# Interleaving of the latent input projections at the start of a layer, and moving the residual's gain and bias into the FFN weight phase

A Trainium2 kernel in Tile, reviewed for correctness before it was run.

## The reference

~~~python
import math
import jax, jax.numpy as jnp
from jax import lax
import numpy as np
D_MODEL = 1024
BATCH = 1
SEQ = 1024
DEPTH = 2
N_MIXERS = 4
GROUP_W = D_MODEL // N_MIXERS
D_MIX = N_MIXERS * GROUP_W
MLA_HEADS = 4
MLA_V_DIM = GROUP_W // MLA_HEADS
MLA_NOPE_DIM = MLA_V_DIM // 2
MLA_ROPE_DIM = MLA_V_DIM // 4
MLA_Q_LORA = GROUP_W
MLA_KV_LORA = GROUP_W // 2
ATTN_BLOCK = 128
SSD_HEADS = 4
SSD_HEAD_DIM = GROUP_W // SSD_HEADS
SSD_INNER = SSD_HEADS * SSD_HEAD_DIM
SSD_GROUPS = 2
SSD_STATE = 128
SSD_XBC = SSD_INNER + 2 * SSD_GROUPS * SSD_STATE
SSD_CONV = 4
SSD_CHUNK = 128
RET_HEADS = 4
RET_HEAD_DIM = GROUP_W // RET_HEADS
RET_CHUNK = 128
LRU_WIDTH = GROUP_W
LRU_BLOCKS = 4
LRU_BLOCK_DIM = LRU_WIDTH // LRU_BLOCKS
LRU_CONV = 4
LRU_C = 8.0
D_FF = ((8 * D_MODEL + 3 * 256 - 1) // (3 * 256)) * 256
ROPE_THETA = 10000.0
NORM_EPS = 1e-5
ALPHA = (2.0 * DEPTH) ** 0.25
BETA = (8.0 * DEPTH) ** -0.25
N_IN = (MLA_Q_LORA + MLA_KV_LORA + MLA_ROPE_DIM + SSD_INNER + SSD_XBC + SSD_HEADS
        + 4 * GROUP_W + 2 * LRU_WIDTH)
F32 = jnp.float32
kernel_name = "hybrid_mla_ssd_retention_rglru_block"
def _in_splits():
    widths = [MLA_Q_LORA, MLA_KV_LORA, MLA_ROPE_DIM,
              SSD_INNER, SSD_XBC, SSD_HEADS,
              GROUP_W, GROUP_W, GROUP_W, GROUP_W,
              LRU_WIDTH, LRU_WIDTH]
    return [int(v) for v in np.cumsum(widths)[:-1]]
def layernorm(x, g, b):
    xf = x.astype(F32)
    mu = jnp.mean(xf, -1, keepdims=True)
    var = jnp.mean(jnp.square(xf - mu), -1, keepdims=True)
    return ((xf - mu) * lax.rsqrt(var + NORM_EPS) * g + b).astype(x.dtype)
def rmsnorm(x, g):
    xf = x.astype(F32)
    return (xf * lax.rsqrt(jnp.mean(jnp.square(xf), -1, keepdims=True) + NORM_EPS) * g).astype(x.dtype)
def rope(x, positions):
    d = x.shape[-1]
    inv = ROPE_THETA ** (-jnp.arange(0, d, 2, dtype=F32) / d)
    ang = positions.astype(F32)[..., None] * inv
    cos = jnp.cos(ang)[:, :, None, :].astype(x.dtype)
    sin = jnp.sin(ang)[:, :, None, :].astype(x.dtype)
    x1, x2 = x[..., : d // 2], x[..., d // 2:]
    return jnp.concatenate([x1 * cos - x2 * sin, x1 * sin + x2 * cos], -1)
def causal_dwconv(x, w, b):
    k, c = w.shape
    y = lax.conv_general_dilated(x, w[:, None, :], window_strides=(1,), padding=[(k - 1, 0)],
                                 dimension_numbers=("NWC", "WIO", "NWC"), feature_group_count=c)
    return y + b
def mla_mixer(cq, ckv, kr, positions, g_q, w_uq, g_kv, w_ukv):
    b, s, _ = cq.shape
    dqk = MLA_NOPE_DIM + MLA_ROPE_DIM
    q = (rmsnorm(cq, g_q) @ w_uq).reshape(b, s, MLA_HEADS, dqk)
    q = jnp.concatenate([q[..., :MLA_NOPE_DIM], rope(q[..., MLA_NOPE_DIM:], positions)], -1)
    kv = (rmsnorm(ckv, g_kv) @ w_ukv).reshape(b, s, MLA_HEADS, MLA_NOPE_DIM + MLA_V_DIM)
    k_rope = jnp.broadcast_to(rope(kr[:, :, None, :], positions), (b, s, MLA_HEADS, MLA_ROPE_DIM))
    k = jnp.concatenate([kv[..., :MLA_NOPE_DIM], k_rope], -1)
    v = kv[..., MLA_NOPE_DIM:]
    scale = dqk ** -0.5
    nb = s // ATTN_BLOCK
    q_blocks = q.reshape(b, nb, ATTN_BLOCK, MLA_HEADS, dqk).transpose(1, 0, 2, 3, 4)
    k_pos = jnp.arange(s)
    def block(args):
        qb, i = args
        q_pos = i * ATTN_BLOCK + jnp.arange(ATTN_BLOCK)
        sc = jnp.einsum("bqhd,bkhd->bhqk", qb, k, preferred_element_type=F32) * scale
        sc = jnp.where(k_pos[None, :] <= q_pos[:, None], sc, -jnp.inf)
        p = jax.nn.softmax(sc, axis=-1).astype(v.dtype)
        return jnp.einsum("bhqk,bkhd->bqhd", p, v)
    o = lax.map(block, (q_blocks, jnp.arange(nb)))
    return o.transpose(1, 0, 2, 3, 4).reshape(b, s, MLA_HEADS * MLA_V_DIM)
def ssd_chunked(x, a, bm, cm):
    b, s, h, p = x.shape
    n = bm.shape[-1]
    c, l = s // SSD_CHUNK, SSD_CHUNK
    x = x.reshape(b, c, l, h, p)
    bm = bm.reshape(b, c, l, h, n)
    cm = cm.reshape(b, c, l, h, n)
    a_cs = jnp.cumsum(a.reshape(b, c, l, h).transpose(0, 3, 1, 2), -1)
    tril = jnp.tril(jnp.ones((l, l), dtype=bool))
    seg = jnp.exp(jnp.where(tril, a_cs[..., :, None] - a_cs[..., None, :], -jnp.inf))
    y_diag = jnp.einsum("bclhn,bcshn,bhcls,bcshp->bclhp", cm, bm, seg, x)
    decay_to_end = jnp.exp(a_cs[..., -1:] - a_cs)
    chunk_states = jnp.einsum("bclhn,bhcl,bclhp->bchpn", bm, decay_to_end, x)
    chunk_decay = jnp.exp(a_cs[..., -1])
    def step(state, inp):
        st, dec = inp
        return state * dec[..., None, None] + st, state
    _, prev = lax.scan(step, jnp.zeros((b, h, p, n), F32),
                       (chunk_states.transpose(1, 0, 2, 3, 4), chunk_decay.transpose(2, 0, 1)))
    prev = prev.transpose(1, 0, 2, 3, 4)
    y_off = jnp.einsum("bclhn,bchpn,bhcl->bclhp", cm, prev, jnp.exp(a_cs))
    return (y_diag + y_off).reshape(b, s, h, p)
def ssd_mixer(z, xbc, dt_raw, conv_w, conv_b, dt_bias, a_log, d_skip, norm_g):
    b, s, _ = z.shape
    xbc = jax.nn.silu(causal_dwconv(xbc, conv_w, conv_b)).astype(F32)
    gn = SSD_GROUPS * SSD_STATE
    rep = SSD_HEADS // SSD_GROUPS
    xs = xbc[..., :SSD_INNER].reshape(b, s, SSD_HEADS, SSD_HEAD_DIM)
    bm = jnp.repeat(xbc[..., SSD_INNER:SSD_INNER + gn].reshape(b, s, SSD_GROUPS, SSD_STATE), rep, axis=2)
    cm = jnp.repeat(xbc[..., SSD_INNER + gn:].reshape(b, s, SSD_GROUPS, SSD_STATE), rep, axis=2)
    dt = jax.nn.softplus(dt_raw.astype(F32) + dt_bias.astype(F32))
    a = -jnp.exp(a_log.astype(F32))
    y = ssd_chunked(xs * dt[..., None], dt * a, bm, cm) + xs * d_skip.astype(F32)[:, None]
    y = y.reshape(b, s, SSD_INNER) * jax.nn.silu(z.astype(F32))
    return rmsnorm(y, norm_g.astype(F32)).astype(z.dtype)
def retention_mixer(q, k, v, g, positions, gn_g, gn_b):
    b, s, _ = q.shape
    H, d, l = RET_HEADS, RET_HEAD_DIM, RET_CHUNK
    c = s // l
    q = rope(q.reshape(b, s, H, d), positions).astype(F32)
    k = rope(k.reshape(b, s, H, d), positions).astype(F32) * (d ** -0.5)
    v = v.reshape(b, s, H, d).astype(F32)
    log_gamma = jnp.log1p(-(2.0 ** (-5.0 - jnp.arange(H, dtype=F32))))
    idx = jnp.arange(l, dtype=F32)
    rel = idx[:, None] - idx[None, :]
    intra = jnp.where(rel >= 0, jnp.exp(log_gamma[:, None, None] * jnp.maximum(rel, 0.0)), 0.0)
    q_dec = jnp.exp(log_gamma[None, :] * (idx[:, None] + 1.0))[None, :, :, None]
    k_dec = jnp.exp(log_gamma[None, :] * (l - 1.0 - idx[:, None]))[None, :, :, None]
    c_dec = jnp.exp(log_gamma * l)[None, :, None, None]
    def to_chunks(t):
        return t.reshape(b, c, l, H, d).transpose(1, 0, 2, 3, 4)
    def step(state, inp):
        qc, kc, vc = inp
        sc = jnp.einsum("bihd,bjhd->bhij", qc, kc) * intra
        o = jnp.einsum("bhij,bjhe->bihe", sc, vc) + jnp.einsum("bihd,bhde->bihe", qc, state) * q_dec
        state = state * c_dec + jnp.einsum("bjhd,bjhe->bhde", kc * k_dec, vc)
        return state, o
    _, o = lax.scan(step, jnp.zeros((b, H, d, d), F32), (to_chunks(q), to_chunks(k), to_chunks(v)))
    o = o.transpose(1, 0, 2, 3, 4).reshape(b, s, H, d)
    mu = jnp.mean(o, -1, keepdims=True)
    var = jnp.mean(jnp.square(o - mu), -1, keepdims=True)
    o = ((o - mu) * lax.rsqrt(var + NORM_EPS)).reshape(b, s, H * d) * gn_g + gn_b
    return (jax.nn.silu(g.astype(F32)) * o).astype(g.dtype)
def _linear_recurrence_combine(left, right):
    a1, b1 = left
    a2, b2 = right
    return a1 * a2, a2 * b1 + b2
def rglru_mixer(xb, gb, conv_w, conv_b, w_a, b_a, w_x, b_x, a_param):
    b, s, _ = xb.shape
    u = causal_dwconv(xb, conv_w, conv_b).astype(F32)
    ub = u.reshape(b, s, LRU_BLOCKS, LRU_BLOCK_DIM)
    r = jax.nn.sigmoid(jnp.einsum("bsgi,gij->bsgj", ub, w_a.astype(F32)).reshape(b, s, LRU_WIDTH) + b_a)
    i = jax.nn.sigmoid(jnp.einsum("bsgi,gij->bsgj", ub, w_x.astype(F32)).reshape(b, s, LRU_WIDTH) + b_x)
    log_a = -LRU_C * r * jax.nn.softplus(-a_param.astype(F32))
    a = jnp.exp(log_a)
    inp = jnp.sqrt(-jnp.expm1(2.0 * log_a)) * (i * u)
    _, h = lax.associative_scan(_linear_recurrence_combine, (a, inp), axis=1)
    return (h * jax.nn.gelu(gb.astype(F32))).astype(xb.dtype)
def swiglu(x, w_in, w_out):
    gu = x @ w_in
    return (jax.nn.silu(gu[..., :D_FF]) * gu[..., D_FF:]) @ w_out
def setup_inputs(seed: int = 0) -> dict:
    key = jax.random.key(seed)
    ks = iter(jax.random.split(key, 40))
    L = DEPTH
    def nrm(shape, scale):
        return jax.random.normal(next(ks), shape, F32) * scale
    def gain(shape):
        return 1.0 + nrm(shape, 0.02)
    x = jax.random.normal(next(ks), (BATCH, SEQ, D_MODEL), F32)
    positions = jnp.broadcast_to(jnp.arange(SEQ, dtype=jnp.int32)[None, :], (BATCH, SEQ))
    w_in = nrm((L, D_MODEL, N_IN), D_MODEL ** -0.5)
    mla_g_q = gain((L, MLA_Q_LORA))
    mla_w_uq = nrm((L, MLA_Q_LORA, MLA_HEADS * (MLA_NOPE_DIM + MLA_ROPE_DIM)), MLA_Q_LORA ** -0.5)
    mla_g_kv = gain((L, MLA_KV_LORA))
    mla_w_ukv = nrm((L, MLA_KV_LORA, MLA_HEADS * (MLA_NOPE_DIM + MLA_V_DIM)), MLA_KV_LORA ** -0.5)
    ssd_conv_w = nrm((L, SSD_CONV, SSD_XBC), SSD_CONV ** -0.5)
    ssd_conv_b = nrm((L, SSD_XBC), 0.02)
    u = jax.random.uniform(next(ks), (L, SSD_HEADS), F32)
    dt0 = jnp.exp(u * (math.log(0.1) - math.log(0.001)) + math.log(0.001))
    ssd_dt_bias = dt0 + jnp.log(-jnp.expm1(-dt0))
    ssd_a_log = jnp.log(jax.random.uniform(next(ks), (L, SSD_HEADS), F32, 1.0, 16.0))
    ssd_d = gain((L, SSD_HEADS))
    ssd_norm_g = gain((L, SSD_INNER))
    ret_gn_g = gain((L, GROUP_W))
    ret_gn_b = nrm((L, GROUP_W), 0.02)
    lru_conv_w = nrm((L, LRU_CONV, LRU_WIDTH), LRU_CONV ** -0.5)
    lru_conv_b = nrm((L, LRU_WIDTH), 0.02)
    lru_w_a = nrm((L, LRU_BLOCKS, LRU_BLOCK_DIM, LRU_BLOCK_DIM), LRU_BLOCK_DIM ** -0.5)
    lru_b_a = nrm((L, LRU_WIDTH), 0.02)
    lru_w_x = nrm((L, LRU_BLOCKS, LRU_BLOCK_DIM, LRU_BLOCK_DIM), LRU_BLOCK_DIM ** -0.5)
    lru_b_x = nrm((L, LRU_WIDTH), 0.02)
    a_c = jax.random.uniform(next(ks), (L, LRU_WIDTH), F32, 0.9, 0.999)
    a_s = a_c ** (1.0 / LRU_C)
    lru_a_param = jnp.log(a_s) - jnp.log1p(-a_s)
    w_out = nrm((L, D_MIX, D_MODEL), BETA * D_MIX ** -0.5)
    ln1_g = gain((L, D_MODEL))
    ln1_b = nrm((L, D_MODEL), 0.02)
    w_ffn_in = nrm((L, D_MODEL, 2 * D_FF), D_MODEL ** -0.5)
    w_ffn_out = nrm((L, D_FF, D_MODEL), BETA * D_FF ** -0.5)
    ln2_g = gain((L, D_MODEL))
    ln2_b = nrm((L, D_MODEL), 0.02)
    return {"x": x, "positions": positions, "w_in": w_in,
            "mla_g_q": mla_g_q, "mla_w_uq": mla_w_uq, "mla_g_kv": mla_g_kv, "mla_w_ukv": mla_w_ukv,
            "ssd_conv_w": ssd_conv_w, "ssd_conv_b": ssd_conv_b, "ssd_dt_bias": ssd_dt_bias,
            "ssd_a_log": ssd_a_log, "ssd_d": ssd_d, "ssd_norm_g": ssd_norm_g,
            "ret_gn_g": ret_gn_g, "ret_gn_b": ret_gn_b,
            "lru_conv_w": lru_conv_w, "lru_conv_b": lru_conv_b, "lru_w_a": lru_w_a, "lru_b_a": lru_b_a,
            "lru_w_x": lru_w_x, "lru_b_x": lru_b_x, "lru_a_param": lru_a_param,
            "w_out": w_out, "ln1_g": ln1_g, "ln1_b": ln1_b,
            "w_ffn_in": w_ffn_in, "w_ffn_out": w_ffn_out, "ln2_g": ln2_g, "ln2_b": ln2_b}
def reference(x, positions, w_in, mla_g_q, mla_w_uq, mla_g_kv, mla_w_ukv,
              ssd_conv_w, ssd_conv_b, ssd_dt_bias, ssd_a_log, ssd_d, ssd_norm_g,
              ret_gn_g, ret_gn_b,
              lru_conv_w, lru_conv_b, lru_w_a, lru_b_a, lru_w_x, lru_b_x, lru_a_param,
              w_out, ln1_g, ln1_b, w_ffn_in, w_ffn_out, ln2_g, ln2_b):
    splits = _in_splits()
    for l in range(DEPTH):
        h = x @ w_in[l]
        cq, ckv, kr, z, xbc, dt_raw, rq, rk, rv, rg, lx, lg = jnp.split(h, splits, axis=-1)
        y_a = mla_mixer(cq, ckv, kr, positions, mla_g_q[l], mla_w_uq[l], mla_g_kv[l], mla_w_ukv[l])
        y_b = ssd_mixer(z, xbc, dt_raw, ssd_conv_w[l], ssd_conv_b[l], ssd_dt_bias[l], ssd_a_log[l],
                        ssd_d[l], ssd_norm_g[l])
        y_c = retention_mixer(rq, rk, rv, rg, positions, ret_gn_g[l], ret_gn_b[l])
        y_d = rglru_mixer(lx, lg, lru_conv_w[l], lru_conv_b[l], lru_w_a[l], lru_b_a[l],
                          lru_w_x[l], lru_b_x[l], lru_a_param[l])
        mix = jnp.concatenate([y_a, y_b, y_c, y_d], axis=-1) @ w_out[l]
        x = layernorm(ALPHA * x + mix, ln1_g[l], ln1_b[l])
        x = layernorm(ALPHA * x + swiglu(x, w_ffn_in[l], w_ffn_out[l]), ln2_g[l], ln2_b[l])
    return x
_drawn_inputs = setup_inputs
def setup_inputs(seed=0):
    import zlib
    import numpy as np
    out = dict(_drawn_inputs(seed))
    spreads = {}
    factors = {'mla_g_q': 8.0,
     'mla_g_kv': 8.0,
     'ssd_conv_b': 8.0,
     'ssd_d': 8.0,
     'ssd_norm_g': 8.0,
     'ret_gn_g': 8.0,
     'ret_gn_b': 8.0,
     'lru_conv_b': 3.183,
     'lru_b_a': 64.0,
     'lru_b_x': 36.099}
    for name, (base, spread) in spreads.items():
        noise = np.random.default_rng([zlib.crc32(name.encode()), seed]).standard_normal(out[name].shape)
        drawn = base * np.exp(spread * noise) if base else spread * noise
        out[name] = __import__('jax').numpy.asarray(drawn.astype(out[name].dtype))
    for name, factor in factors.items():
        out[name] = (out[name] * factor).astype(out[name].dtype)
    return out
~~~

## The kernel before

This version passed the check below.

Parts that the change does not touch are left out, as marked.

~~~python
import math
from contextlib import ExitStack
import numpy as np
import concourse.bass as bass
import concourse.tile as tile
from concourse import mybir
from concourse._compat import with_exitstack
F32 = mybir.dt.float32
F32R = mybir.dt.float32r
BF16 = mybir.dt.bfloat16
I32 = mybir.dt.int32
AF = mybir.ActivationFunctionType
ALU = mybir.AluOpType
AX = mybir.AxisListType
DM = 1024
S = 1024
DEPTH = 2
DFF = 2816
NF = DFF // 128
NP = NF // 2
KT = DM // 128
NT = S // 128
EPS = 1e-5
ALPHA = (2.0 * DEPTH) ** 0.25
GELU_A = math.sqrt(0.044715)
GELU_C = math.sqrt(2.0 / math.pi)
LAG = 2
WO = (0, 3, 1, 2)
C_ID, C_TRI, C_NEG, C_RM, C_DQ, C_BM, C_KD, C_CD, C_SEL, C_BO, C_ROT, C_ONE, C_PI, NCON = (
    0, 128, 256, 384, 896, 1152, 1280, 1284, 1286, 1414, 1416, 1420, 1421, 1422)
P_LW, P_LB, P_BA, P_BX, P_AP, P_XW, P_XB, P_GQ, P_GKV, P_NG, P_GNG, P_GNB, P_DS, P_DTB, P_AL, P_LG, P_LO, NPAR = (
    0, 8, 10, 12, 14, 16, 40, 46, 48, 49, 51, 53, 55, 57, 61, 65, 73, 81)
IN_TILES = ["cq0", "cq1", "ckv", "lx0", "lx1", "xs0", "xs1", "B0", "B1", "C0", "C1",
            "rk0", "rk1", "rq0", "rq1", "rv0", "rv1", "lg0", "lg1", "z0", "z1", "rg0", "rg1"]
IN_START = {"cq": 0, "ckv": 256, "z": 400, "xs": 656, "B": 912, "C": 1168,
# ... lines 36 to 72 left out
def trunk(ctx, tc, xT, xtok, pos, w_in, w_kd, w_att, w_lru, w_out, w_f1, w_f2, par, ln, con, out, dbg=None, depth=DEPTH, stop=None):
    nc = tc.nc
    V, A, G, PE = nc.vector, nc.scalar, nc.gpsimd, nc.tensor
    cp = ctx.enter_context(tc.tile_pool(name="cp", bufs=1))
    xp = ctx.enter_context(tc.tile_pool(name="xp", bufs=1))
    wp = ctx.enter_context(tc.tile_pool(name="wp", bufs=1))
    tp = ctx.enter_context(tc.tile_pool(name="tp", bufs=1))
    sp = ctx.enter_context(tc.tile_pool(name="sp", bufs=2))
    pp = ctx.enter_context(tc.tile_pool(name="pp", bufs=1, space=bass.MemoryType.PSUM))
    dp = ctx.enter_context(tc.tile_pool(name="dp", bufs=1, space=bass.MemoryType.DRAM))
    def T(name, dt=F32):
        return tp.tile([128, 1024], dt, name=name, tag="T", bufs=12)
    def Pt(name, dt=F32):
        return tp.tile([128, 1024], dt, name=name, tag="P", bufs=4)
    def H(name, dt=F32):
        return tp.tile([128, 512], dt, name=name, tag="H", bufs=11)
    def small(name, n, dt=F32, bufs=1):
        return sp.tile([128, n], dt, name=name, bufs=bufs)
    def bankA():
        return pp.tile([128, 512], F32, name="pa", tag="A", bufs=2)
    def bankO():
        return pp.tile([128, 512], F32, name="po", tag="O", bufs=2)
    def bankB():
        return pp.tile([128, 512], F32, name="pb", tag="B", bufs=4)
# ... lines 97 to 111 left out
    def dump(name, ap, sl=None):
        if dbg is not None and name in dbg:
            d = dbg[name]
            nc.sync.dma_start(out=d if sl is None else d[sl], in_=ap)
    def mm(out, l, r, start, stop, more=False):
        PE.matmul(out=out, lhsT=l, rhs=r, start=start, stop=stop, **({"skip_group_check": True} if more else {}))
    cst = cp.tile([128, NCON], F32, name="cst")
# ... lines 119 to 121 left out
    identb = cp.tile([128, 128], BF16, name="identb")
    negb = cp.tile([128, 128], BF16, name="negb")
    sel = cp.tile([128, 128], F32R, name="sel")
    def load_constants():
        nc.sync.dma_start(out=cst, in_=con)
        V.tensor_copy(out=identb, in_=ident)
        V.tensor_copy(out=negb, in_=cst[:, C_NEG:C_NEG + 128])
        V.tensor_copy(out=sel, in_=cst[:, C_SEL:C_SEL + 128])
    mhalf = cp.tile([128, 8], F32, name="mhalf")
    V.memset(mhalf, -0.5)
    xh = xp.tile([128, KT, S], F32R, name="xh")
    xl = xp.tile([128, KT, S], F32R, name="xl")
    tab_d = dp.tile([128, S], F32, name="tab_d")
    x1_d = dp.tile([NT, 128, DM], F32, name="x1_d")
    x2_d = dp.tile([NT, 128, DM], F32, name="x2_d")
    ha_d = dp.tile([7, 4, 128, NP, 128], F32, name="ha_d")
    wt_d = dp.tile([NF, 128, DM], F32, name="wt_d")
# ... lines 139 to 141 left out
    def wtile(name, part, kind, dt=F32R):
        return wp.tile([128, 1024], dt, name=name, tag=kind + part, bufs=2 if kind == "v" else 3)
    def wpair(name, kind=None):
        if kind is None:
            kind = kinds.pop(0)
            kinds.append(kind)
        return [wtile(name, part, kind) for part in "hl"]
    def load_w(src, eng=V, kind=None, between=None):
        raw = wp.tile([128, 1024], F32, name="raw", tag="raw", bufs=4)
        hi, lo = wpair("w", kind)
        for c in (slice(0, 256), slice(256, 1024)) if between else (slice(0, 1024),):
            nc.sync.dma_start(out=raw[:, c], in_=src[:, c])
            A.copy(out=hi[:, c], in_=raw[:, c])
            sub_f32(lo[:, c], raw[:, c], hi[:, c], V if c.stop == 256 else eng)
            if between and c.stop == 256:
                between()
        return hi, lo
# ... lines 159 to 190 left out
    pending = []
    def flush(n=0):
        while len(pending) > n:
            pending.pop(0)()
# ... lines 195 to 199 left out
    HALF = [slice(0, 512), slice(512, 1024)]
    ahead = {}
    def fm_steps(src, evac, key):
# ... lines 203 to 205 left out
        def pieces(hf):
            box = []
            def piece(n):
                if not w:
                    load()
                if n == 0:
                    box.append(bankA())
                product(box[0], w[0], w[1], HALF[hf], range(2 * n, 2 * n + 2))
            return step([lambda n=n: piece(n) for n in range(4)] + [lambda: evac(hf, HALF[hf], box[0])])
        return [pieces(0), pieces(1), load]
    def step(parts):
# ... lines 217 to 220 left out
        return f
    def run(*lists):
        for l in lists:
            for f in l:
                f()
    def merge(core, filler, cost=None):
# ... lines 227 to 229 left out
        for f, w in zip(core, cost):
            f()
            at_ += w
            while j < m and (j + 1) * sum(cost) <= at_ * m:
                filler[j]()
                j += 1
        run(filler[j:])
    def row(ap, c):
        return ap[:, c:c + 1]
    def rope_rows():
# ... lines 240 to 257 left out
        ts(ang, ang, cst[:, c + 3:c + 4], None, ALU.mult, None)
        nc.sync.dma_start(out=tab_d, in_=ang)
    def table(out, rows):
        for b, i in enumerate(rows):
# ... lines 262 to 266 left out
    def load_x(hf, ks):
        for k in ks:
            raw = T("x0")
            for j in (slice(0, 1), slice(1, 2)) if hf == k == 0 else (slice(0, 2),):
                r2 = raw.rearrange("p (k c) -> p k c", k=2)[:, j]
                nc.sync.dma_start(out=r2, in_=xT[hf, k].rearrange("p (k c) -> p k c", k=2)[:, j])
                h2 = xh[:, 2 * k + j.start:2 * k + j.stop, HALF[hf]]
                A.copy(out=h2, in_=r2)
                sub_f32(xl[:, 2 * k + j.start:2 * k + j.stop, HALF[hf]], r2, h2)
    for L in range(depth):
        pr = sp.tile([128, NPAR], F32, name="pr")
        hp = sp.tile([128, NPAR], F32, name="hp")
        def load_params():
            nc.sync.dma_start(out=pr, in_=par[L])
            ts(hp, pr, 0.5, None, ALU.mult, None)
        it = {n: i for i, n in enumerate(IN_TILES)}
        def in_steps(n, evac):
            return fm_steps(w_in[L, it[n]], evac, (L, n))
        def raw_steps(n, box, after=None, pool=Pt, half=None):
            def ev(hf, c, ps):
                if hf == 0:
                    box.append(pool("r_" + n))
                A.copy(out=box[0][:, c], in_=ps)
                if half is not None:
                    half(box[0], c)
            st = in_steps(n, ev)
            if after is None:
                return st[:2]
            return [st[0], step(st[1].parts + [lambda: after(box[0])])]
        cqh, cql, sq, st = [], [], [], []
        for i in range(2):
            h_, l_, s_ = T("cqh", F32R), T("cql", F32R), Pt("cqs")
            def ev(hf, c, ps, i=i, h_=h_, l_=l_, s_=s_):
                act(s_[:, c], ps, AF.Square)
                act(h_[:, c], ps, AF.Identity, scale=row(pr, P_GQ + i))
                stt(l_[:, c], ps, row(pr, P_GQ + i), h_[:, c].bitcast(F32), ALU.mult, ALU.subtract)
            st.append(in_steps(f"cq{i}", ev))
            cqh.append(h_), cql.append(l_), sq.append(s_)
        kinds[:] = ["v"]
        if L == 0:
            st[0][2](lambda: load_x(0, (0,)))
            load_x(0, (1, 2))
            st[1][2]()
            load_x(0, (3,))
            load_params()
            load_x(1, range(4))
            load_constants()
        else:
            st[0][2]()
            load_params()
        st[0][0]()
        if L == 0:
            rope_rows()
        flush(2)
        st[1][0]()
        flush()
        st[0][1]()
        st[1][1]()
        tt(sq[0], sq[0], sq[1], ALU.add, G)
        ckr, cks = T("ckr"), Pt("cks")
        def ev(hf, c, ps):
            act(cks[:, c], ps, AF.Square)
            act(ckr[:, c], ps, AF.Identity, scale=row(pr, P_GKV))
        run(in_steps("ckv", ev)[:2])
        wr = wp.tile([128, 1024], F32, name="raw", tag="raw", bufs=4)
        nc.sync.dma_start(out=wr[:, 0:512], in_=w_kd[L])
        wkd = wtile("wkd", "h", "w").rearrange("p (k m) -> p k m", k=KT)
        wr = wr[:, 0:512].rearrange("p (k m) -> p k m", k=KT)
        A.copy(out=wkd[:, :, 0:64], in_=wr)
        sub_f32(wkd[:, :, 64:128], wr, wkd[:, :, 0:64])
        krdt = Pt("krdt")
        for c in HALF:
            ps = bankA()
            for k in range(KT):
                mm(ps, wkd[:, k], xh[:, k, c], k == 0, False)
                mm(ps, wkd[:, k], xl[:, k, c], False, k == KT - 1)
            A.copy(out=krdt[0:64, c], in_=ps[0:64])
            tt(krdt[0:64, c], krdt[0:64, c], ps[64:128], ALU.add)
        tq = T("tq")
        table(tq, (None, 3, None, 3))
        ssq = bankB()
        for t in range(NT):
            c = slice(128 * t, 128 * t + 128)
            mm(ssq[:, t:t + 1], sq[0][:, c], one, True, True)
        for t in range(NT):
            c = slice(128 * t, 128 * t + 128)
            mm(ssq[:, 8 + t:9 + t], cks[:, c], one, True, True)
        scq = small("scq", 8)
        rkv = small("rkv", 8)
        rstd(rkv, ssq[:, 8:16], 1.0 / 128, EPS, 8)
        rstd(scq, ssq[:, 0:8], 1.0 / 256, EPS, 8)
        ts(scq, scq, 48.0 ** -0.5, None, ALU.mult, None)
        nscq = small("nscq", 8)
        ts(nscq, scq, -1.0, None, ALU.mult, None)
# ... lines 361 to 365 left out
        LOW, UPP = slice(0, 64), slice(64, 128)
        qs = []
        for p in range(2):
            q2 = wpair("qs", "w")
            m = slice(128 * p, 128 * p + 128)
            for c in HALF:
                ps = bankB()
                for k in range(2):
# ... lines 374 to 378 left out
                for q_, hi, lo in ((q2[0], LOW, UPP), (q2[1], UPP, LOW)):
                    A.copy(out=q_[hi, c], in_=qr[hi])
                    sub_f32(q_[lo, c], qr[hi], q_[hi, c])
            qs.append(q2)
        run(x_steps[:1])
        ckh, ckl = T("ckh", F32R), T("ckl", F32R)
        for hf, c in enumerate(HALF):
            ps = bankB()
            for t in range(4):
# ... lines 388 to 404 left out
        for p in range(2):
            k2, l_ = [T("ks", F32R), T("ks", F32R)], T("kl", F32R)
            m = slice(128 * p, 128 * p + 128)
            for c in HALF:
                ps = bankB()
                mm(ps, wkh[:, m], ckh[:, c], True, False)
# ... lines 411 to 413 left out
                for k_, hi, lo in ((k2[0], LOW, UPP), (k2[1], UPP, LOW)):
                    A.copy(out=k_[hi, c], in_=ps[hi])
                    A.copy(out=k_[lo, c], in_=ps[hi])
                    sub_f32(l_[hi, c], ps[hi], k_[hi, c])
            ks.append(k2), kl.append(l_)
        vt = [T("vt"), T("vt")]
        for g in range(4):
# ... lines 421 to 428 left out
            A.copy(out=vt[g // 2][:, 512 * (g % 2):512 * (g % 2) + 512], in_=ps)
        run(x_steps[1:2])
        ya = []
        probs, pts = {}, {}
        def att_scores(p, i, j):
# ... lines 434 to 439 left out
            for b in range(nb):
# ... lines 441 to 448 left out
                V.tensor_reduce(out=mx[:, b:b + 1], in_=ps[:, :n], axis=AX.X, op=ALU.max)
                sc.append((ps, n))
            if nb == 2:
                tt(mx[:, 0:1], mx[:, 0:1], mx[:, 1:2], ALU.max)
# ... lines 453 to 455 left out
            for b, (ps, n) in enumerate(sc):
                pb = H("pb")
                act(pb[:, :n], ps[:, :n], AF.Exp, scale=row(scq, i), bias=bias, accum_out=sm[:, b:b + 1])
                pr_.append((pb, n))
            if nb == 2:
                tt(sm[:, 0:1], sm[:, 0:1], sm[:, 1:2], ALU.add)
# ... lines 462 to 466 left out
        def att_transpose(p, i, j):
            tl = []
            for pb, n in probs.pop((p, i, j)):
# ... lines 470 to 473 left out
                A.copy(out=th[:, :n], in_=ps[:, :n])
                tl.append(th)
            pts[p, i, j] = tl
        def att_out(p, i):
            if i == 0:
                ya.append(wpair("ya", "w"))
            po = bankO()[:, 0:128]
            t2 = [pts.pop((p, i, j)) for j in range(2)]
# ... lines 482 to 501 left out
        acs_d = dp.tile([32, 128], F32, name="acs_d", bufs=2)
        def ssd_dt():
# ... lines 504 to 512 left out
            V.tensor_copy(out=acT[0:32], in_=ps[0:32, 64:192])
            nc.sync.dma_start(out=acs_d, in_=acT[0:32])
            V.tensor_copy(out=acs, in_=ps[:, 0:32])
            tt(dte, ps[:, 32:64], acs, ALU.subtract)
# ... lines 517 to 524 left out
        def xbc_conv(n, box):
            j = ("xs0", "xs1", "B0", "B1", "C0", "C1").index(n)
            u = []
            def conv_step():
                u.append(T("cv"))
                conv(u[0], box[0], lambda k: row(hp, P_XW + 4 * j + k), row(hp, P_XB + j))
            def gate_step():
# ... lines 532 to 546 left out
        kinds[:] = ["v", "v", "w"]
        run([ssd_dt])
        xs, Bf, Cf = ([xbc[n + "0"], xbc[n + "1"]] for n in ("xs", "B", "C"))
        state = [None]
        half_done = {}
        def ssd_front(c):
            cc = slice(128 * c, 128 * c + 128)
            d4 = slice(4 * c, 4 * c + 4)
            seg = H("seg")
            nc.sync.dma_start(out=seg, in_=acs_d[d4].rearrange("h l -> (h l)").partition_broadcast(128))
            tr_ = bankO()
            for i in range(2):
# ... lines 559 to 564 left out
            E2 = sp.tile([128, 2, 128], F32, name="E2")
# ... lines 566 to 585 left out
        def ssd_back(c):
# ... lines 587 to 599 left out
            if c < NT - 1:
                sn = sp.tile([128, 256], F32, name="st", tag="st")
# ... lines 602 to 648 left out
        def ret_chunk(c):
# ... lines 650 to 684 left out
            if c < NT - 1:
                sn = sp.tile([128, 256], F32, name="rst", tag="st")
# ... lines 687 to 693 left out
        def to_dram(src, n):
# ... lines 695 to 698 left out
            d = dp.tile([32, 128], F32, name="rows_d", bufs=2)
# ... lines 700 to 766 left out
        def z_steps(i):
            def after(g):
# ... lines 769 to 771 left out
                act(g_, yb[i], AF.Square)
                zs.append(g_)
            return raw_steps(f"z{i}", [], after, T)
        zr = []
        def z_rstd():
            tt(zs[0], zs[0], zs[1], ALU.add, G)
            ssq = bankB()
            for t in range(NT):
                mm(ssq[:, t:t + 1], zs[0][:, 128 * t:128 * t + 128], one, True, True)
            zr.append(small("rb", 8))
            rstd(zr[0], ssq[:, 0:8], 1.0 / 256, 4.0 * EPS, 8)
        def z_norm():
            d = to_dram(zr[0], 8)
            b_ = T("zb")
            nc.sync.dma_start(out=b_, in_=d[0:8].rearrange("t l -> (t l)").partition_broadcast(128))
            for p in range(2):
                tt(yb[p], yb[p], b_, ALU.mult)
        def rg_steps(i):
            def after(g):
                q = T("rgq")
                act(q, g, AF.Tanh, scale=0.5)
                stt(g, q, 1.0, g, ALU.add, ALU.mult)
                rgs.append(g)
            return raw_steps(f"rg{i}", [], after, T)
        rgs = []
        x0, x1 = (raw_steps(f"lx{i}", lxb[i], None, T) for i in range(2))
        l0, l1, z0, z1 = lru_steps(0), lru_steps(1), z_steps(0), z_steps(1)
        lg0 = lg_steps(0)
        fill = x0 + [lru_prep] + l0[:1] + x1[:1] + l0[1:4] + x1[1:] + l0[4:]
        fill += l1[:1] + z0[:1] + l1[1:] + z0[1:] + z1 + [z_rstd] + lg0[:1] + [z_norm] + lg0[1:] + lg_steps(1)
        merge([lambda c=c: ret_chunk(c) for c in range(NT)],
              fill)
        run(rg_steps(0), [ret_norm], rg_steps(1))
        for i in range(2):
            tt(yc[i], yc[i], rgs[i], ALU.mult)
        for c in HALF:
            for k in (0, 1):
                A.copy(out=xh[:, k, c], in_=ya[k][0][:, c])
# ... lines 810 to 819 left out
        for k in range(8):
            dump("y", xh[:, k].bitcast(F32), k)
        acc = []
        for t in range(NT):
            a_ = T("acc")
            nc.scalar.dma_start(out=a_, in_=xtok[t] if L == 0 else x2_d[t])
            acc.append(a_)
        def ln_load(j, tile_=H):
            r = []
            for k in range(2):
                for i in range(2):
                    h_ = tile_("lnp")[:, 0:512]
                    nc.scalar.dma_start(out=h_, in_=ln[L, 2 * j + k, :, 512 * i:512 * i + 512])
                    r.append(h_)
            return r[0:2], r[2:4]
        def layer_norm(t, gb=None):
            a_ = acc[t]
            stt_ = sp.tile([128, 2, 6], F32, name="bst")
            for i in range(2):
# ... lines 839 to 842 left out
            rstd(rs, mv[:, 1:2], 1.0, EPS, 1)
            if t >= NT - 2 and gb is None:
                ts(a_, a_, mv[:, 0:1], rs, ALU.subtract, ALU.mult)
                return
            if t >= NT - 2:
                for i in range(2):
                    h_ = a_[:, HALF[i]]
                    stt(h_, h_, mv[:, 0:1], gb[0][i], ALU.subtract, ALU.mult)
                    stt(h_, h_, rs, gb[1][i], ALU.mult, ALU.add)
                return
            nm = small("lnm", 1, bufs=2)
            stt(nm, mv[:, 0:1], -1.0, rs, ALU.mult, ALU.mult)
            act(a_, a_, AF.Identity, scale=rs, bias=nm)
            for i in range(2) if gb else ():
                h_ = a_[:, HALF[i]]
                tt(h_, h_, gb[0][i], ALU.mult, G)
                tt(h_, h_, gb[1][i], ALU.add)
        def to_x(t):
            c = slice(128 * t, 128 * t + 128)
            for i in range(2):
                ps = bankB()
                for j in range(4):
                    PE.transpose(out=ps[:, 128 * j:128 * j + 128], in_=acc[t][:, 512 * i + 128 * j:512 * i + 128 * j + 128], identity=ident)
                p4 = ps.rearrange("p (k l) -> p k l", k=4)
                A.copy(out=xh[:, 4 * i:4 * i + 4, c], in_=p4)
                sub_f32(xl[:, 4 * i:4 * i + 4, c], p4, xh[:, 4 * i:4 * i + 4, c])
        unit, sums = {}, []
        def to_units(t):
            q, o = t // 2, 128 * (t % 2)
            if t == 0:
                for i in range(2):
                    for c in (0, 2):
                        unit[i, c] = Pt("xf").rearrange("p (k l) -> p k l", k=4)
            if o == 0 and q % 2:
                for i in range(2):
                    unit[i, q] = T("xf").rearrange("p (k l) -> p k l", k=4)
            for i in range(2):
                ps = bankB()
                for j in range(4):
                    PE.transpose(out=ps[:, 128 * j:128 * j + 128], in_=acc[t][:, 512 * i + 128 * j:512 * i + 128 * j + 128], identity=ident)
                for j in range(4):
                    u_, p_ = unit[i, q][:, j, o:o + 128], ps[:, 128 * j:128 * j + 128]
# ... lines 885 to 889 left out
            def to_raw(i):
                h_, l_ = (v[:, 4 * i:4 * i + 4, xc] for v in (xh, xl))
                A.copy(out=h_, in_=unit[i, q])
                sub_f32(l_, unit[i, q], h_)
            if q < 2:
                to_raw(0)
# ... lines 896 to 899 left out
            tt(b11, b12, b11, ALU.subtract)
            h_, l_ = (v[:, 0:4, xc] for v in (xh, xl))
            A.copy(out=h_, in_=b11)
            sub_f32(l_, b11, h_)
            to_raw(1)
            tt(b12, b22, b12, ALU.subtract)
# ... lines 906 to 912 left out
        def split(n, h):
            if h == 0:
                f_ = {1: (T, T, T, T), 2: (T, Pt, T, Pt), 3: (T, T, T, Pt)}[n]
                f_ = [x("xs", F32R).rearrange("p (k c) -> p k c", k=2) for x in f_]
                sums.append([f_[:2], f_[2:]])
            r = unit[{1: (1, 2 + h), 2: (0, 2 + h), 3: (1, h)}[n]]
            for kp in range(2):
                h_, l_ = (v[:, :, 256 * h:256 * h + 256] for v in sums[n - 1][kp])
                A.copy(out=h_, in_=r[:, 2 * kp:2 * kp + 2])
                sub_f32(l_, r[:, 2 * kp:2 * kp + 2], h_)
        kinds[:] = ["w", "v", "w", "v", "w"]
        for ch in range(2):
            wo = [load_w(w_out[L, ch, k]) for k in range(4)]
            oc = HALF[ch]
            banks = {}
            def part(t, ks):
                c = slice(128 * t, 128 * t + 128)
                for k in ks:
                    wh, wl = (w.rearrange("p (k n) -> p k n", k=2)[:, k % 2] for w in wo[WO.index(k // 2)])
                    mm(banks[t], xh[:, k, c], wh, k == 0, False)
                    mm(banks[t], xl[:, k, c], wh, False, False)
# ... lines 934 to 938 left out
            for t in range(NT):
                if ch == 0:
                    part(t, (4, 5))
                else:
                    banks[t] = bankO()
                    part(t, (0, 1, 6, 7, 2, 3, 4, 5))
                stt(acc[t][:, oc], acc[t][:, oc], ALPHA, banks[t], ALU.mult, ALU.add)
                if ch == 1:
                    layer_norm(t)
                    nc.sync.dma_start(out=x1_d[t], in_=acc[t])
                    pending.append(lambda t=t: to_units(t))
                    flush(LAG)
        LO, HI = HALF
        A11, A12, A22, S1, S2, S3, S4 = range(7)
        hid, later = {}, []
        def to_h(f, hf, src):
            def put(m, t_):
                nc.sync.dma_start(out=ha_d[m, :, :, f // 2].rearrange("t p l -> p t l"),
                                  in_=t_.rearrange("p (t l) -> p t l", t=4))
            hid[f % 2, hf] = src
            if f % 2 == 0:
                if hf == 0:
                    put(A11, src)
                    return
                def diff(p_=hid[0, 0], q_=src):
                    s3 = H("s3")
                    tt(s3, p_, q_, ALU.subtract, G)
                    put(S3, s3)
                later.append(diff)
                return
            if hf == 0:
                put(A12, src)
                return
            put(A22, src)
            def rest(s1=hid[0, 1], s2=hid[0, 0], s4=hid[1, 0], q_=src):
                tt(s1, s1, q_, ALU.add, G)
                put(S1, s1)
                tt(s2, s1, s2, ALU.subtract, G)
                put(S2, s2)
                tt(s4, s4, s2, ALU.subtract, G)
                put(S4, s4)
            later.append(rest)
        W2_AT = (4, 6, 7, 9, 10, 12, 13, 15, 16, 18, 19)
        def w2_sums(j):
            r0, r1 = (wp.tile([128, 1024], F32, name="w2s", tag="raw", bufs=4) for _ in range(2))
            nc.sync.dma_start(out=r0, in_=w_f2[L, 2 * j])
            nc.sync.dma_start(out=r1, in_=w_f2[L, 2 * j + 1])
            b11, b12, b21, b22 = (r[:, c] for r in (r0, r1) for c in HALF)
            tt(b11, b12, b11, ALU.subtract, G)
            tt(b12, b22, b12, ALU.subtract, G)
            tt(b22, b22, b11, ALU.subtract, G)
            tt(b21, b21, b22, ALU.subtract, G)
            nc.sync.dma_start(out=wt_d[2 * j], in_=r0)
            nc.sync.dma_start(out=wt_d[2 * j + 1], in_=r1)
        def f_weights(f):
            g, u = (wp.tile([128, 1024], F32, name="raw", tag="raw", bufs=4) for _ in range(2))
            nc.sync.dma_start(out=g, in_=w_f1[L, 2 * f])
            nc.sync.dma_start(out=u, in_=w_f1[L, 2 * f + 1])
            gw = wpair("ws")
            def split(w, r):
                A.copy(out=w[0], in_=r)
                sub_f32(w[1], r, w[0])
            split(gw, g)
            def others():
                uw = [H("uw", F32R), H("uw", F32R)]
                s12, s34 = (wpair("ws") for _ in range(2))
                split(uw, u[:, HI])
                eng = V if f < 3 else G
                tt(g[:, LO], g[:, LO], u[:, LO], ALU.subtract, eng)
                tt(u[:, LO], u[:, LO], u[:, HI], ALU.add, eng)
                tt(u[:, HI], u[:, HI], g[:, LO], ALU.subtract, eng)
                split(s12, u)
                tt(g[:, HI], g[:, HI], u[:, HI], ALU.subtract, eng)
                split(s34, g)
                run(later)
                later.clear()
                if f in W2_AT:
                    w2_sums(W2_AT.index(f))
                return uw, s12, s34
            return gw, others
        def f_block(f):
            gw, others = f_weights(f)
            d = {}
            def prod(ps, w, c, x_, new):
                wh, wl = (v.rearrange("p (k m) -> p k m", m=128)[:, 4 * c:4 * c + 4] for v in w)
                for k in range(4):
                    if x_ == 0:
                        bh, bl = (v[:, k, HI] for v in (xh, xl))
                    elif isinstance(x_, int):
                        bh, bl = (v[:, k % 2] for v in sums[x_ - 1][k // 2])
                    else:
                        bh, bl = (v[:, 4 * x_[0] + k, HALF[x_[1]]] for v in (xh, xl))
                    mm(ps, wh[:, k], bh, new and k == 0, False, not new)
                    mm(ps, wh[:, k], bl, False, False, not new)
                    mm(ps, wl[:, k], bh, False, k == 3, not new)
            def copy(n):
                d[n] = H("fb")
                A.copy(out=d[n], in_=d["U"])
            def one():
                d["U"] = bankB()
                prod(d["U"], gw, 0, (0, 0), True)
                copy("p")
            def two():
                z = bankA()
                prod(z, gw, 1, (1, 0), True)
                tt(d["p"], d["p"], z, ALU.add)
            def three():
                prod(d["U"], d["s12"], 1, 1, False)
                copy("q")
# ... lines 1048 to 1068 left out
        def row_half(src, f, o):
            return lambda j: src[2 * j + f][:, HALF[o]]
        w2 = w_f2[L]
        prods = [(A11, row_half(w2, 0, 0)), (A12, row_half(w2, 1, 0)), (S2, row_half(wt_d, 1, 1)), (S1, row_half(wt_d, 0, 0)),
                 (S3, row_half(wt_d, 0, 1)), (S4, row_half(w2, 1, 1)), (A22, row_half(wt_d, 1, 0))]
        def b_load(m, j):
            st_ = H("w2r")
            nc.sync.dma_start(out=st_, in_=prods[m][1](j))
            t_ = (Pt if j % 4 == 3 else T)("w2", F32R)
            A.copy(out=t_[:, LO], in_=st_)
# ... lines 1079 to 1082 left out
        m0()
        run((a1, a2))
        flush(1)
        run((b1, b2))
        n_ = f_block(2)
        flush()
        m1()
        run((n_[1], n_[2], a4, b4, a3, b3, a5, b5, n_[0], a6, b6, a7, b7))
        for f in range(2, NF):
            if f == NF - 1:
                bs = [b_load(0, j) for j in range(4)]
            now = n_
            run(now[3:6])
            if f + 1 < NF:
                n_ = f_block(f + 1)
                run((n_[1], now[6], n_[2], now[7], n_[0]))
            else:
                run(now[6:])
        run(later)
        chain = [(0, True), (1, True), (0, False), (1, True), (0, False), (1, False), (0, False)]
        GROUPS = ((0, 4), (4, 4), (8, 3))
        places = [(k, 512) for k in range(4)] + [(0, 0), (1, 0)] + [(k, 512) for k in range(4, KT)]
        def a_load(m, t):
            r = []
            for j0, n in GROUPS:
                k, o = places.pop(0)
                if o:
                    places.append((k, o))
                hi, lo = (v[:, k, o:o + 128 * n] for v in (xh, xl))
                nc.sync.dma_start(out=lo.bitcast(F32), in_=ha_d[prods[m][0], t, :, j0:j0 + n].rearrange("p f l -> p (f l)"))
                A.copy(out=hi, in_=lo.bitcast(F32))
                sub_f32(lo, lo.bitcast(F32), hi)
                r.append((hi, lo))
            return r
        def acc_load(t):
            if t < 4:
                acc[t] = wp.tile([128, 1024], F32, name="acc2", tag="raw", bufs=4)
            else:
                acc[t] = wtile("acc2", "hl"[t % 2], "v" if t < 6 else "w", F32)
            h_ = a_now[0][0][:, 0:1].bitcast(F32)
            tt(acc[t][:, 0:1], h_, h_, ALU.subtract, G)
            nc.sync.dma_start(out=acc[t], in_=x1_d[t])
            for i in range(2):
                h_ = acc[t][:, HALF[i]]
                tt(h_, h_, gb[0][i], ALU.mult, G)
                tt(h_, h_, gb[1][i], ALU.add, G)
        def behind(m, t, ps, sets):
            a0, a1 = acc[t], acc[4 + t] if 4 + t in loaded else None
            if m == 0:
                stt(a0[:, LO], a0[:, LO], ALPHA, ps, ALU.mult, ALU.add)
            elif m == 1:
                tt(a0[:, LO], a0[:, LO], ps, ALU.add)
            elif m == 2:
                stt(a0[:, HI], a0[:, HI], ALPHA, ps, ALU.mult, ALU.add)
            elif m == 4:
                stt(a1[:, HI], a1[:, HI], ALPHA, ps, ALU.mult, ALU.add)
                tt(a1[:, HI], a1[:, HI], sets[1][t], ALU.add)
            elif m == 5:
                tt(a0[:, HI], a0[:, HI], ps, ALU.add)
            elif m == 6:
                stt(a1[:, LO], a1[:, LO], ALPHA, ps, ALU.mult, ALU.add)
        loaded = set()
        sets = [[None] * 4, [None] * 4]
        fresh = [lambda t: bankO() if t < 2 else bankA(), lambda t: bankB()]
        a_next = a_load(0, 0)
        bs += [b_load(0, j) for j in range(4, NP)]
        nbs = []
        for m in range(7):
            which, new = chain[m]
            for t in range(4):
                a_now = a_next
                if (m, t) != (6, 3):
                    a_next = a_load(m + (t + 1) // 4, (t + 1) % 4)
                if m < 6:
                    lo_, hi_ = (0, 2, 4, 6, NP)[t:t + 2]
                    nbs += [b_load(m + 1, j) for j in range(lo_, hi_)]
                if m == 5 and t == 0:
                    gb = ln_load(1)
                if m == 6 and t == 0 and L + 1 < depth:
                    ahead[L + 1, "cq0"] = load_w(w_in[L + 1, it["cq0"]], eng=G, kind="v")
                if new:
                    sets[which][t] = fresh[which](t)
                ps = sets[which][t]
                for j in range(NP):
                    hh, hl = (v[:, 128 * (j % 4):128 * (j % 4) + 128] for v in a_now[j // 4])
                    wh, wl = bs[j][:, LO], bs[j][:, HI]
                    mm(ps, hh, wh, new and j == 0, False, not new)
                    mm(ps, hl, wh, False, False, not new)
                    mm(ps, hh, wl, False, j == NP - 1, not new)
                if m == 0 and t == 0:
                    gb = ln_load(0)
                if m == 0 or m == 3:
                    acc_load(t + 4 * (m == 3))
                    loaded.add(t + 4 * (m == 3))
                behind(m, t, ps, sets)
                if m < 5:
                    continue
                tk = t + 4 * (m == 6)
                layer_norm(tk, gb)
                if L + 1 < depth:
                    nc.scalar.dma_start(out=x2_d[tk], in_=acc[tk])
                    pending.append(lambda to_x=to_x, t=tk: to_x(t))
                    flush(max(LAG, t + 1) if m == 6 else LAG)
                else:
                    for q, c in ((nc.scalar, HALF[0]), (nc.sync, HALF[1])):
                        q.dma_start(out=out[tk][:, c], in_=acc[tk][:, c])
            bs, nbs = nbs, []
def layout(i):
    f = {k: np.asarray(v) for k, v in i.items()}
    d = {}
    x = f["x"][0]
    d["xT"] = np.ascontiguousarray(x.T).reshape(KT // 2, 2, 128, 2, 512).transpose(3, 0, 2, 1, 4).reshape(2, KT // 2, 128, 1024)
    d["xtok"] = np.ascontiguousarray(x).reshape(NT, 128, DM)
    d["pos"] = np.ascontiguousarray(np.broadcast_to(f["positions"][0][None, :], (128, S)))
    w = f["w_in"]
    tiles = []
    for n in IN_TILES:
        base = n.rstrip("01")
        o = IN_START[base] + 128 * (int(n[-1]) if n[-1] in "01" else 0)
        t = w[:, :, o:o + 128]
        tiles.append(t.reshape(DEPTH, KT, 128, 128).transpose(0, 2, 1, 3))
    t = np.zeros((DEPTH, DM, 64), w.dtype)
    t[:, :, 0:4] = w[:, :, 1424:1428]
# ... lines 1206 to 1239 left out
    d["par"] = par
    ln = np.stack([f["ln1_g"], f["ln1_b"], f["ln2_g"], f["ln2_b"]], 1)
    d["ln"] = np.broadcast_to(ln[:, :, None, :], (DEPTH, 4, 128, DM))
    d["con"] = constants()
    return {k: np.ascontiguousarray(v) for k, v in d.items()}
def kernel(**inputs):
# ... lines 1246 to 1249 left out
    aps = {k: nc.dram_tensor("in_" + k, a.shape, mybir.dt.from_np(a.dtype), kind="ExternalInput").ap()
           for k, a in arrays.items()}
    out = nc.dram_tensor("out_x", (NT, 128, DM), F32, kind="ExternalOutput").ap()
# ... lines 1253 to 1257 left out
~~~

## The change

The first half of `ckv`'s projection is issued before the last `to_x` transposes are flushed, so that the tensor engine has more work that needs only the first 512 tokens. The second halves of `cq0`, `cq1` and `ckv` then run in a row. In the FFN, the first layernorm's gain and bias are applied to the stored rows `x1_d` one token tile at a time during the f-blocks, and written back. `acc_load` then no longer applies them, so the first layernorm's gain and bias need no GpSimd work in the output-product phase.

~~~diff
--- before.py
+++ after.py
@@ -318,17 +318,18 @@
         if L == 0:
             rope_rows()
         flush(2)
         st[1][0]()
-        flush()
-        st[0][1]()
-        st[1][1]()
-        tt(sq[0], sq[0], sq[1], ALU.add, G)
         ckr, cks = T("ckr"), Pt("cks")
         def ev(hf, c, ps):
             act(cks[:, c], ps, AF.Square)
             act(ckr[:, c], ps, AF.Identity, scale=row(pr, P_GKV))
-        run(in_steps("ckv", ev)[:2])
+        st.append(in_steps("ckv", ev))
+        st[2][0]()
+        flush()
+        for s_ in st:
+            s_[1]()
+        tt(sq[0], sq[0], sq[1], ALU.add, G)
         wr = wp.tile([128, 1024], F32, name="raw", tag="raw", bufs=4)
         nc.sync.dma_start(out=wr[:, 0:512], in_=w_kd[L])
         wkd = wtile("wkd", "h", "w").rearrange("p (k m) -> p k m", k=KT)
         wr = wr[:, 0:512].rearrange("p (k m) -> p k m", k=KT)
@@ -978,8 +979,20 @@
                 tt(s4, s4, s2, ALU.subtract, G)
                 put(S4, s4)
             later.append(rest)
         W2_AT = (4, 6, 7, 9, 10, 12, 13, 15, 16, 18, 19)
+        X1_AT = (4, 6, 8, 10, 12, 14, 16, 18)
+        x1_gb = []
+        def residual(t):
+            if t == 0:
+                for k in range(2):
+                    x1_gb.append(T("x1gb"))
+                    nc.sync.dma_start(out=x1_gb[k], in_=ln[L, k])
+            r = T("x1")
+            nc.sync.dma_start(out=r, in_=x1_d[t])
+            tt(r, r, x1_gb[0], ALU.mult)
+            tt(r, r, x1_gb[1], ALU.add)
+            nc.sync.dma_start(out=x1_d[t], in_=r)
         def w2_sums(j):
             r0, r1 = (wp.tile([128, 1024], F32, name="w2s", tag="raw", bufs=4) for _ in range(2))
             nc.sync.dma_start(out=r0, in_=w_f2[L, 2 * j])
             nc.sync.dma_start(out=r1, in_=w_f2[L, 2 * j + 1])
@@ -1013,8 +1026,10 @@
                 run(later)
                 later.clear()
                 if f in W2_AT:
                     w2_sums(W2_AT.index(f))
+                if f in X1_AT:
+                    residual(X1_AT.index(f))
                 return uw, s12, s34
             return gw, others
         def f_block(f):
             gw, others = f_weights(f)
@@ -1121,12 +1136,8 @@
                 acc[t] = wtile("acc2", "hl"[t % 2], "v" if t < 6 else "w", F32)
             h_ = a_now[0][0][:, 0:1].bitcast(F32)
             tt(acc[t][:, 0:1], h_, h_, ALU.subtract, G)
             nc.sync.dma_start(out=acc[t], in_=x1_d[t])
-            for i in range(2):
-                h_ = acc[t][:, HALF[i]]
-                tt(h_, h_, gb[0][i], ALU.mult, G)
-                tt(h_, h_, gb[1][i], ALU.add, G)
         def behind(m, t, ps, sets):
             a0, a1 = acc[t], acc[4 + t] if 4 + t in loaded else None
             if m == 0:
                 stt(a0[:, LO], a0[:, LO], ALPHA, ps, ALU.mult, ALU.add)
@@ -1168,10 +1179,8 @@
                     wh, wl = bs[j][:, LO], bs[j][:, HI]
                     mm(ps, hh, wh, new and j == 0, False, not new)
                     mm(ps, hl, wh, False, False, not new)
                     mm(ps, hh, wl, False, j == NP - 1, not new)
-                if m == 0 and t == 0:
-                    gb = ln_load(0)
                 if m == 0 or m == 3:
                     acc_load(t + 4 * (m == 3))
                     loaded.add(t + 4 * (m == 3))
                 behind(m, t, ps, sets)
~~~

## The check

The check is the build for the chip, then a run in the instruction-level simulator with its race detector on. The run must end, and the outputs must be finite and agree with the reference within bounds. The ways it can end:

A. it passes
B. a data race: two accesses to the same memory (SBUF, PSUM or DRAM) that nothing orders, a PSUM bank conflict among them
C. a semaphore race: a wait that different increments can meet, or an increment or clear that is not ordered with a wait and can change what the wait sees
D. deadlock or hang: instructions wait on each other for ever, whether the build finds the cycle, the simulator stops, or the run times out
E. NaN or inf turns up in an output or on the way
F. wrong values: finite, but they differ from the reference by more than the check allows
G. a read of memory that was never written or still holds another tile's data, or an access out of bounds
H. the build refuses the kernel: no space, an operand or instruction that the hardware rules do not allow, or a check of the builder such as low-precision accumulation
I. the chip stops the program with an error

## The review, before the run

**Weight slots at the layer start (least trusted).** `kinds[:] = ["v"]` stands before the three projections, so every default `load_w` there takes kind `v`. `wtile` gives that kind `bufs=2 if kind == "v" else 3`, so the tags `vh` and `vl` have two slots each. Nothing in the change touches `kinds`.

The old order was cq0 half 0, cq1 half 0, cq0 half 1, cq1 half 1, then ckv. At most two weight pairs were live, because cq0's pair had seen its last read before ckv's pair was first written.

The new order is cq0 half 0, cq1 half 0, ckv half 0 (`st[2][0]()`), and then `for s_ in st: s_[1]()`. A piece loads its weights on first use (`if not w: load()`), and the same `w` serves both halves. At `st[2][0]()` three pairs are needed:
- cq0's pair is still to be read by `st[0][1]`.
- cq1's pair is still to be read by `st[1][1]`.
- ckv's pair is about to be written by `A.copy(out=hi[:, c], ...)`, the third tile on a two-slot tag.

**Can reordering rescue it?** The scheduler could run cq0's second half early if that work were ready. Each half opens its own `bankA()`, on tag `A` with `bufs=2`:
- #1 is cq0 half 0.
- #2 is cq1 half 0.
- #3 is ckv half 0.
- #4 is cq0 half 1.
- #5 is cq1 half 1.

Tiles of one tag are first written in code order, so #4 cannot be written before #3. The first matmul into #3 reads ckv's `hi`. That tile needs a `vh` slot, which is freed only after the matmuls into #4 (cq0) or #5 (cq1). So #4 waits for #3, #3 waits for a slot, and the slot waits for #4 or #5. The cycle closes with real counts: three pairs, two slots.

It is already present at L = 0, where `st[0][2](...)` and `st[1][2]()` fill both `v` slots. At L = 1 the pair from `ahead` (`kind="v"`) and cq1's pair do the same. The free `w` slots do not help, because the tags differ. The `raw` staging has four slots and is not the limit.

**PSUM.** Evacuation of #1 and #2 depends only on first-half work, so the banks themselves come free. Only the order of first writes on the tag binds.

**Closures.** The loop variable `s_` is rebound by `for s_ in st`, but the cq evacuations bind `s_=s_` as defaults. The ckv `ev` is passed before any rebinding. Safe.

**Sum of squares.** `tt(sq[0], sq[0], sq[1], ALU.add, G)` still follows both second halves. Safe.

**`residual` slots.** From f = 4 the `sums` hold 4 + 2 + 3 = 9 `T` tiles. Two `x1gb` and one `x1` make 12, exactly `bufs=12`. The four `unit` tiles on `T` are last read in `to_units`, before the f loop. The last residual is at f = 18, before `b_load` at f = 21 takes `T` tiles. Tight but sound.

**`x1_d` ordering.** Its write after `layer_norm(t)`, the read and write-back in `residual`, and the read in `acc_load` are all accesses to one tracked DRAM tile. `X1_AT` has eight entries for t = 0..7, so each row is scaled exactly once. The f-block for 4 is issued after the earlier flush, and x1 is stored before that.

**Layouts and numerics.** `ln[L, k]` is [128, 1024] and k = 0, 1 are ln1's gain and bias. The arithmetic is the same product and sum, moved from GpSimd to the default engine.

**`gb`.** `ln_load(0)` is gone with its only reader. `gb = ln_load(1)` at m = 5, t = 0 precedes `layer_norm(tk, gb)`. Safe.

The FFN half looks right. The projection reorder exceeds its slots, and a deadlock over slots is found at build time.

A 8%, B 1%, C 0%, D 86%, E 0%, F 2%, G 1%, H 2%, I 0%.

Forecast: D.

## The result

The version deadlocked.

~~~text
DeadlockException: Deadlock detected!
Tile w_229 (needed by I-232, InstTensorCopy from kernel.py::154) is waiting for a slot of tag 'vh' of pool 'wp' (bufs=2); all of that tag's slots are held by w_121, w_97.
Tile ea_10018 (needed by I-11444, InstTensorTensor from kernel.py::505) is waiting for a slot of tag 'ea' (without tag= or offset=, a tile's tag is its name) of pool 'sp' (bufs=1); all of that tag's slots are held by ea_661.
Tile nap_12225 (needed by I-12351, InstTensorScalarPtr from kernel.py::101) is waiting for a slot of tag 'nap' (without tag= or offset=, a tile's tag is its name) of pool 'sp' (bufs=1); all of that tag's slots are held by nap_2868.
Tile raw_1240 (needed by I-1243, InstDMACopy from kernel.py::153) is waiting for a slot of tag 'raw' (without tag= or offset=, a tile's tag is its name) of pool 'wp' (bufs=4); all of that tag's slots are held by raw_228, raw_484, raw_719, raw_971.
If the tiles on a line above must be live at the same time, raise bufs= for their tag or give some of them another tag.
  line 1262, in kernel: with tile.TileContext(nc, schedule_with_timeline_sim=True) as tc:
~~~

## The repair

A later version passed the same check. Against the failing version:

~~~diff
--- before.py
+++ after.py
@@ -313,28 +313,27 @@
             load_constants()
         else:
             st[0][2]()
             load_params()
         st[0][0]()
         if L == 0:
             rope_rows()
         flush(2)
         st[1][0]()
+        flush()
+        st[0][1]()
+        st[1][1]()
+        tt(sq[0], sq[0], sq[1], ALU.add, G)
         ckr, cks = T("ckr"), Pt("cks")
         def ev(hf, c, ps):
             act(cks[:, c], ps, AF.Square)
             act(ckr[:, c], ps, AF.Identity, scale=row(pr, P_GKV))
-        st.append(in_steps("ckv", ev))
-        st[2][0]()
-        flush()
-        for s_ in st:
-            s_[1]()
-        tt(sq[0], sq[0], sq[1], ALU.add, G)
+        run(in_steps("ckv", ev)[:2])
         wr = wp.tile([128, 1024], F32, name="raw", tag="raw", bufs=4)
         nc.sync.dma_start(out=wr[:, 0:512], in_=w_kd[L])
         wkd = wtile("wkd", "h", "w").rearrange("p (k m) -> p k m", k=KT)
         wr = wr[:, 0:512].rearrange("p (k m) -> p k m", k=KT)
         A.copy(out=wkd[:, :, 0:64], in_=wr)
         sub_f32(wkd[:, :, 64:128], wr, wkd[:, :, 0:64])
         krdt = Pt("krdt")
         for c in HALF:
             ps = bankA()
~~~

## Which parts matter

Each of these was run through the same check:

- only the part of the repair at lines 322 to 322 (from `ckr, cks = T("ckr"), Pt("cks")`) of the failing version: gave wrong values ("output 0 (1, 1024, 1024): relative error 6.243e-02 (under 2e-2 is asked for); farthest at (0, 188, 458): -2.063751459121704 for -0.5881192088127136")
- only the part of the repair at lines 326 to 331 (from `st.append(in_steps("ckv", ev))`) of the failing version: read memory that it had not written, or went out of bounds ("RuntimeError: Attempt to read data for sbuf tensor cqs_92 (id: 17) accessed memory that's uninitialized")

## Why

**The fault.** The reordered projections keep three weight pairs live on a tag that has two slots. `kinds[:] = ["v"]` governs the loads there, and `wtile` gives that kind `bufs=2 if kind == "v" else 3`. The message confirms the tag and the count: `'vh'`, `bufs=2`.

**Code order.** First come cq0 half 0 and cq1 half 0, whose loads write two pairs. Next comes `st[2][0]()`, which loads ckv's pair. Only then does `for s_ in st: s_[1]()` run the second halves. `if not w: load()` makes both halves of a projection share one pair. So cq0's and cq1's pairs are written before ckv's, but their last reads stand after ckv's first write.

**The numbers.** I-232 comes from line 154, the `A.copy(out=hi[:, c], ...)` of `load_w`. It needs w_229, and the holders w_97 and w_121 were created earlier. In code order ckv's load is the third of kind v, which fits w_229 as ckv's high part, with w_97 and w_121 as those of cq0 and cq1 in layer 0.

**Why reordering does not save it.** Each half opens its own `bankA()`, and tiles of one tag are first written in code order. The bank for ckv half 0 is third; those for the second halves of cq0 and cq1 are fourth and fifth. The third bank's first matmul needs ckv's weights. Those need a `vh` slot. A slot comes free only after the matmuls into the fourth or fifth bank, which may not be first written before the third. The cycle is closed.

**The other lines of the message.** raw_228 is numbered just before w_229, which fits it being ckv's staging tile, held because I-232 has not read it. The waits on `raw_1240`, `ea_10018` and `nap_12225` look like later work piling up behind the stop. What keeps each of their holders busy is not shown.

**The repair.** It restores the old order: flush, both second halves, the sum, then the whole of ckv. cq0's pair is finished before ckv's is first written, so two slots suffice. This is a cure, not a silenced check. It touches nothing in the FFN, and the version with `residual`, `X1_AT` and the shortened `acc_load` passes. That half of the change therefore does not cause the failure by itself, and the cycle traced above contains none of its code. The reorder without it was not run.

**The parts.** Neither part passes alone, yet neither run reports the deadlock.
- **Only lines 326–331:** the second-half calls and the sum disappear, so nothing reads cq0's or cq1's weights after ckv's load. The second half of `sq[0]` is then never written, and the `ssq` matmuls read it. This gives the uninitialised read of a `cqs` tile.
- **Only line 322:** the second halves are called twice and `tt(sq[0], sq[0], sq[1], ...)` runs twice. Half 0 of `sq[0]` then holds sq0 + 2·sq1, so the queries' scale is wrong for the first 512 tokens. The farthest error, at token 188, fits. The repeated pieces write `box[0]`, a bank already first written. They are not behind ckv's bank, so they can run ahead of ckv's load and free the slots. That would explain the missing deadlock and supports the part played by bank order. It assumes that the left-out body of `step` simply runs its parts again.

**Not settled.** A third `v` slot, or kind `w` for ckv's load, might also break the cycle while keeping the new order. Neither was run, and the SBUF space for it is not shown.

## On a chip

The fault does not reach a chip: the build finds the cycle over slots and produces no schedule to run. This rests on the `DeadlockException`, whose traceback points at the `with tile.TileContext(...)` line of `kernel`. Nothing shown says what a hand-placed version with only two weight buffers would do.

## The review in hindsight

The review was right in cause and letter. The deciding step was to count weight pairs in the new order, "the third tile on a two-slot tag", and then not to stop there.

It asked "Can reordering rescue it?" and numbered the `bankA()` tiles #1 to #5, showing that cq0's second half (#4) could not be first written before ckv's first half (#3). That second count matters. The run with only the line-322 part still reads the cq weights after ckv's load in code order, yet it did not deadlock, most likely because its repeated matmuls go into banks already in use. A count of weight slots alone would have predicted a deadlock there too.

It also cleared the FFN half line by line: 12 `T` tiles against `bufs=12`, eight entries in `X1_AT`, and the order of the accesses to `x1_d`. The repaired version keeps that half unchanged and passes. No real flaw appears in the review.

## What to carry to other kernels

When work is moved ahead of the last read of an earlier buffer, recount the live tiles per tag in the new order, using the tag's own `bufs` and not the pool's total. Then ask whether the scheduler could run the late reads early. If each late read needs a fresh tile of another tag, such as a PSUM bank, whose first write stands behind the blocked one, the cycle is closed. When undoing such a reorder, restore both the moved calls and the removed ones: here one part alone left data unwritten and the other summed twice.
